# A change to a kernel

A Trainium2 kernel in raw Bass. Each change is traced through the code before it is run; then its result is given, and at the end why.

## The inputs

From the reference program:

~~~python
D_MODEL = 1024
BATCH = 1
SEQ = 256
DEPTH = 2
GRID_W = 64
CTX_LEN = 256
HEAD_DIM = 64
ROPE_BASE = 10000.0
EPS = 1e-6
NEG_INF = -1e30
ATTN_SCALE = HEAD_DIM ** -0.5
Q_BLOCK = 128
CHUNK = 128
A_GROUPS = 4
A_GROUP_DIM = 128
A_WIDTH = A_GROUPS * A_GROUP_DIM
B_HEADS = 4
B_QK_WIDTH = 2 * B_HEADS * HEAD_DIM
B_V_DIM = 2 * HEAD_DIM
B_V_WIDTH = B_HEADS * B_V_DIM
KV_START = 2 * A_WIDTH + B_QK_WIDTH
EVEN_IN = 2 * A_WIDTH + 2 * B_QK_WIDTH + B_V_WIDTH
EVEN_OUT = A_WIDTH + B_V_WIDTH
C_HEADS = 16
C_KV_HEADS = 4
C_GROUP = C_HEADS // C_KV_HEADS
WINDOW = 128
C_Q_WIDTH = C_HEADS * HEAD_DIM
C_KV_WIDTH = C_KV_HEADS * HEAD_DIM
C_IN = C_Q_WIDTH + 2 * C_KV_WIDTH
FFN_HIDDEN = ((8 * D_MODEL + 3 * 256 - 1) // (3 * 256)) * 256
N_EVEN = (DEPTH + 1) // 2
N_ODD = DEPTH // 2
CHUNK_2 = 64
SWA_HEADS = 8
SWA_KV_HEADS = 2
SWA_GROUP = SWA_HEADS // SWA_KV_HEADS
SWA_WINDOW = 128
SWA_WIN_CHUNKS = (SWA_WINDOW + CHUNK_2 - 1) // CHUNK_2
RWKV_HEADS = 4
RWKV_W_RANK = 64
def setup_inputs(seed=0):
    out = dict(first_inputs(seed))
    for name, value in second_inputs(seed + 1).items():
        if name != "x":
            out[name + "_2"] = value
    return out
def setup_inputs(seed=0):
    import zlib
    import numpy as np
    out = dict(_drawn_inputs(seed))
    spreads = {}
    factors = {'norm1_g': 4.962,
     'norm2_g': 4.889,
     'sgu_b': 2.839,
     'diff_lq1': 8.0,
     'diff_lk1': 2.965,
     'diff_lq2': 2.913,
     'diff_subln_g': 6.918,
     'odd_sink': 8.0,
     'swa_sinks_2': 8.0,
     'rwkv_w_up_2': 4.546,
     'rwkv_a0_2': 8.0,
     'rwkv_k_k_2': 6.424,
     'rwkv_k_a_2': 4.824,
     'rwkv_gn_g_2': 5.117,
     'rwkv_gn_b_2': 8.0,
     'gate_bias_2': 4.828,
     'router_b_2': 5.618}
    for name, (base, spread) in spreads.items():
        noise = np.random.default_rng([zlib.crc32(name.encode()), seed]).standard_normal(out[name].shape)
        drawn = base * np.exp(spread * noise) if base else spread * noise
        out[name] = __import__('jax').numpy.asarray(drawn.astype(out[name].dtype))
    for name, factor in factors.items():
        out[name] = (out[name] * factor).astype(out[name].dtype)
    return out
~~~

## The kernel

This version passes the check below. Parts that the changes do not touch are left out, as marked.

~~~python
from contextlib import ExitStack
from itertools import product
import numpy as np
import concourse.bass as bass
from concourse import mybir
F32 = mybir.dt.float32
F32R = mybir.dt.float32r
U32 = mybir.dt.uint32
ALU = mybir.AluOpType
ACT = mybir.ActivationFunctionType
AX_X = mybir.AxisListType.X
P = 128
D = 1024
KD = D // P
T = 256
TC = 256
TT = T + TC
HD = 64
SCALE = HD ** -0.5
FH = 11
# ... lines 21 to 36 stand in the diff
AHEAD = 4
# ... lines 38 to 43 left out
ALPHA = 4.0 ** 0.25
# ... lines 45 to 62 left out
    at, out = 0, {}
# ... lines 64 to 81 left out
    half = j % 32 < 16
# ... lines 83 to 105 left out
    low = (r // 2 == c64 // 2) & (r > c64)
    high = (r // 2 == c64 // 2) & (r < c64)
# ... lines 108 to 157 left out
    assert sum(n for kind, n in order if kind == "gate") == len(PAIRS) * KD
    assert sum(n for kind, n in order if kind == "branch") == len(PAIRS)
    return order
def stream_plan():
    blocks, starts, projections = [], [], []
# ... lines 163 to 171 left out
        for kk in range(KD):
# ... lines 173 to 178 left out
        for kk in range(KD):
# ... lines 180 to 182 left out
        for kk in range(KD):
# ... lines 184 to 206 left out
    for half in range(2):
# ... lines 208 to 216 left out
    for half in range(2):
# ... lines 218 to 224 left out
        for kk in range(KD):
# ... lines 226 to 228 left out
        for kk in range(KD):
# ... lines 230 to 233 left out
        for kind, n in mixer_fill():
# ... lines 235 to 263 left out
def build(nc, stream, experts, params, consts, xin, final_rows, out):
    with ExitStack() as ctx:
        def sb(name, *shape, dt=F32):
            return ctx.enter_context(nc.sbuf_tensor(name, [P, *shape], dt))
        def sem(name):
            return ctx.enter_context(nc.semaphore(name))
# ... lines 270 to 277 left out
        with ExitStack() as late:
            late.enter_context(nc.sbuf_tensor("under_late", [P, (RING + 2 * SPLIT) * CHUNK * P + KD * TT + NPAR + CO["rot"][0]], F32))
            LAST = late.enter_context(nc.sbuf_tensor("LAST", [P, 2, D], F32))
            XEB = late.enter_context(nc.sbuf_tensor("XEB", [P, KD, P], F32))
            HB = late.enter_context(nc.sbuf_tensor("HB", [P, FH, H], F32))
        with ExitStack() as rounding:
            rounding.enter_context(nc.sbuf_tensor("under_rounded", [P, (RING + 2 * SPLIT) * CHUNK * P], F32))
            XR = rounding.enter_context(nc.sbuf_tensor("XR", [P, KD, TT], F32R))
        slots = sb("slots", RING + 2 * SPLIT, CHUNK * P)
        X = sb("X", KD, TT)
# ... lines 288 to 292 left out
        idx8 = sb("idx8", 2, 8, dt=U32)
        with ExitStack() as feed_forward:
            def ffb(name, *shape, dt=F32):
                return feed_forward.enter_context(nc.sbuf_tensor(name, [P, *shape], dt))
            AH, AL = ffb("AH", KD, TT, dt=F32R), ffb("AL", KD, TT, dt=F32R)
            HH, HL = ffb("HH", FH, TT, dt=F32R), ffb("HL", FH, TT, dt=F32R)
            SQ, RS = ffb("SQ", KD, TT), ffb("RS", TT)
            TMP = ffb("TMP", 2, TT)
        with ExitStack() as projecting:
            PH = projecting.enter_context(nc.sbuf_tensor("PH", [P, KD, TT], F32R))
            projecting.enter_context(nc.sbuf_tensor("gap0", [P, 4096], F32))
            CL = projecting.enter_context(nc.sbuf_tensor("CL", [P, KD, TT], F32R))
            CH1 = projecting.enter_context(nc.sbuf_tensor("CH1", [P, KD, T], F32R))
            PL = projecting.enter_context(nc.sbuf_tensor("PL", [P, KD, TT], F32R))
        with ExitStack() as routing:
            def rtb(name, *shape, dt=F32):
# ... lines 309 to 325 stand in the diff
            ZO = ending.enter_context(nc.sbuf_tensor("ZO", [P, 2, D], F32))
# ... lines 327 to 329 left out
        PHN, PLN, CLN = narrow(PH), narrow(PL), narrow(CL)
        EARLY_HI, EARLY_LO = (buffer[:, :, NARROW:NARROW + T + 2] for buffer in (AH, AL))
        SHIFT_COL, GAIN_COL = T, T + 1
        A = sb("A", KD, TT)
        S = sb("S", SCR)
        bank = [ctx.enter_context(nc.psum_tensor(f"bank{i}", [P, 512], F32)) for i in range(8)]
        NORM, ADA = bank[6], bank[7]
# ... lines 337 to 343 left out
        def pr(name, a=0, b=None):
            lo, hi = PO[name]
            return par[:, lo + a:(hi if b is None else lo + b)]
        def cn(name, a=0, b=None):
            lo, hi = CO[name]
# ... lines 349 to 368 left out
        ident, sel8 = cn("ident"), cn("sel8").rearrange("p (e c) -> p e c", e=8)
# ... lines 370 to 427 left out
        IDXF, CWT = small(130, 4), view(RT0, 2, 8)
# ... lines 429 to 437 stand in the diff
            return PLACE_MORE[:, t, rank:rank + 1] if side and rank < 3 else PLACE[:, t, rank:rank + 1]
        def weight_of(i, t):
            rank = TILES[i][1]
# ... lines 441 to 444 left out
            return bank[2 * half + side]
# ... lines 446 to 453 stand in the diff
            return bank[2 * (q % 2) + (1 - side if alone(k) else side)]
# ... lines 455 to 457 left out
        pair_loaded = [sem(f"pair_loaded{i}") for i in range(PAIR_SLOTS)]
        pair_hi, pair_taken, pair_begun = sem("pair_hi"), sem("pair_taken"), sem("pair_begun")
# ... lines 460 to 492 left out
        router_mm, route_tables, slot_mm, slot_kept = sem("router_mm"), sem("route_tables"), sem("slot_mm"), sem("slot_kept")
# ... lines 494 to 500 stand in the diff
        e_down, e_yh, e_yl, e_sum = sem("expert_down"), sem("expert_yh"), sem("expert_yl"), sem("expert_sum")
        place_kept, last_in, z_var, z_root, z_out = sem("place_kept"), sem("last_in"), sem("z_var"), sem("z_root"), sem("z_out")
# ... lines 503 to 569 left out
        def _(sp):
# ... lines 571 to 583 left out
            for n in range(RING, CHUNKS):
                if n == 4 * RING - 1:
                    sp.dma_start(par[:, FIRST_PAR:], params[:, FIRST_PAR:]).then_inc(tables_in, 16)
                    sp.dma_start(con[:, FIRST_CON:], consts[:, FIRST_CON:]).then_inc(tables_in, 16)
                slot_left(n - RING)
                sp.dma_start(ring[:, n % RING, :], stream[n]).then_inc(w_loaded[n % RING], 16)
            def half_left(p):
                k, r = divmod(p, TILE_PAIRS)
                i = next(i for i, _, kind in sides(k) if kind is HALF)
                if r in UNIT_AT:
                    sp.wait_ge(e_unit, unit_count(k, UNIT_AT[r], i))
                elif r == TILE_PAIRS - 1:
# ... lines 596 to 607 stand in the diff
                elif s < RING:
                    for at in (s, s + 1):
                        slot_left(CHUNKS - 1 - (CHUNKS - 1 - at) % RING)
                else:
# ... lines 612 to 625 stand in the diff
                    cols = slice(half * 512, (half + 1) * 512)
                    sp.dma_start(out[t, :, cols], ZO[:, t, cols]).then_inc(out_done, 16)
            sp.wait_ge(out_done, 16 * 4)
        @block.tensor
        def _(pe):
# ... lines 631 to 660 left out
            def split_tile(o, hi, lo, k, fresh=False, hidden=False):
                for kk in range(k):
# ... lines 663 to 668 left out
                    first = n % CHUNK == 0
# ... lines 670 to 951 left out
            def passes(p, at, w, o, hi, lo, start, stop, begins):
                s = split_pair(p) % PAIR_SPLIT
                ins = pe.matmul(o, hi, WHE[:, s, at:at + w], start=start, stop=False)
                if begins:
# ... lines 956 to 961 stand in the diff
                pe.matmul(bank[5][:, 0:P], ONES[:, :], BEFORE[:, :], start=True, stop=True).then_inc(slot_mm, 1)
                rw = pr("router_w").rearrange("p (k e) -> p k e", k=KD)
                for kk in range(KD):
# ... lines 965 to 1009 stand in the diff
                    for t in range(2):
                        ins = pe.matmul(b[:, c * count * P:(c + 1) * count * P], src[:, t, at:at + P],
# ... lines 1012 to 1028 stand in the diff
                for t in range(2):
                    ins = pe.matmul(b[:, T:T + 1], PICK[:, t, i % 2, :].bitcast(F32), weight_of(i, t), start=t == 0, stop=t == 1)
                ins.then_inc(e_spread, 1)
# ... lines 1032 to 1090 left out
            def pair_step(k, r, i, side, kind):
                p, q = TILE_PAIRS * k + r, min(r // 4, UNITS - 1)
                if r < 22:
                    per = 2 if q < UNITS - 1 else 4
# ... lines 1095 to 1118 stand in the diff
                            pe.wait_ge(e_hl, units_to(k, q - 2))
                    elif r >= 22:
                        for b in (2 * r - 44, 2 * r - 43):
                            if b == 0 and alone(k):
                                pe.wait_ge(e_hidden, units_to(k, UNITS - 2))
                            if b == 0 and not alone(k):
                                pe.wait_ge(e_hl, units_to(k, UNITS - 2))
# ... lines 1126 to 1132 stand in the diff
                        pe.wait_ge(pair_loaded[p % PAIR_SLOTS], 16 * (p // PAIR_SLOTS + 1))
                    for i, side, kind in sides(k):
                        if kind is FULL or alone(k):
                            pair_step(k, r, i, side, kind)
                            if side == 0 and not alone(k):
                                for n in gathers_at(k, r):
                                    gather(hosted, n)
# ... lines 1140 to 1149 stand in the diff
                    if r == last_turn(k):
                        hidden_turned(k, UNITS - 1)
# ... lines 1152 to 1156 left out
                    if r == 29 and k + 1 < len(ROUNDS):
                        for i, _, _ in sides(k + 1):
# ... lines 1159 to 1169 stand in the diff
                if early is None:
# ... lines 1171 to 1434 left out
        def _(act):
            st = dict(u=0, a=0, t=0, g=0, tmp=0, c=0, h=0, ada=0, p=0, pair=0, early=0)
            def f(o, i, fn, **kw):
                return nc.scalar.activation(o, i, fn, **kw)
# ... lines 1439 to 1648 left out
            def pairs_to(upto):
                while st["pair"] < upto:
                    s = st["pair"]
                    p = pair_of(s)
                    act.wait_ge(pair_loaded[p % PAIR_SLOTS], 16 * (p // PAIR_SLOTS + 1))
                    if s >= PAIR_SPLIT:
                        act.wait_ge(pair_begun, s - PAIR_SPLIT + 2)
                    f(WHE[:, s % PAIR_SPLIT, :], pair(p), ACT.Copy).then_inc(pair_hi, 1)
                    st["pair"] += 1
            def gathered(g, n):
                count = GATHERS[g][1]
                act.wait_ge(e_gathered, gathered_units(g) + n + 1)
                blocks = 4 // count
                at = blocks * (n % (2 * count))
                f((XEH if n < 2 * count else XEL)[:, at:at + blocks, 0:count, :],
                  gathered_bank(g, n)[:, :].rearrange("p (a b c) -> p a b c", a=blocks, b=count), ACT.Copy).then_inc(e_xe, 1)
# ... lines 1665 to 1671 left out
            def hidden_silu(k, q):
                for i, side, kind in sides(k):
                    w = P if kind is HALF else unit_width(q)
                    act.wait_ge(e_unit, unit_count(k, q, i))
                    f(hidden_slot(q, side)[:, 0:w], unit_bank(q, side)[:, 0:w], ACT.Silu).then_inc(e_silu, 1)
            def weighted_high(k, half):
                for i, side, kind in sides(k):
                    w = T if kind is HALF else 512
                    act.wait_ge(e_kept, i + 1)
# ... lines 1681 to 1686 stand in the diff
                    if r in UNIT_AT:
                        hidden_silu(k, UNIT_AT[r])
                    if r in turned_at(k):
                        hidden_high(k, turned_at(k)[r])
                    if r == last_turn(k):
                        hidden_high(k, UNITS - 1)
                    for n in gathers_at(k, r):
                        gathered(HOSTED[k], n)
                    if r == 27:
# ... lines 1696 to 1711 stand in the diff
                    f(ROOT[:, t:t + 1], MOMENTS[:, t, 1:2], ACT.Sqrt, bias=pr("eps5_scaled")).then_inc(z_root, 1)
            act.wait_ge(cond_in, 16)
            act.wait_ge(rows_clear, 1)
            f(cs[:, 6:6 + 8 * KD].rearrange("p (k i) -> p k i", i=8)[:, :, 0:2], pr("cvec").rearrange("p (k i) -> p k i", i=2),
              ACT.Silu).then_inc(silu_c, 1)
# ... lines 1717 to 1815 left out
        def _(dve):
            V = nc.vector
            st = dict(u=0, a=0, g=0, tmp=0, chain=0, c=0, h=0, p=0, pair=0)
            def link(ins):
                st["chain"] += 1
                ins.then_inc(dve_chain, 1)
                dve.wait_ge(dve_chain, st["chain"])
# ... lines 1823 to 2092 left out
            def low_to(upto):
                while st["c"] < min(upto, CHUNKS):
                    c, s = st["c"], split_index(st["c"])
                    dve.wait_ge(w_hi, s + 1)
                    V.tensor_tensor(WL[:, s % SPLIT, :], ring[:, c % RING, :], WH[:, s % SPLIT, :].bitcast(F32),
                                    ALU.subtract).then_inc(w_taken, 1)
                    st["c"] += 1
            def hidden_low(q, tt):
                dve.wait_ge(h_hi, st["h"] + q + 1)
                hh, hl = (HH, HL) if tt == TT else (HHN, HLN)
# ... lines 2103 to 2109 stand in the diff
                V.tensor_copy(LGT[0:8, :], bank[6][0:8, 0:T]).then_inc(router_kept, 1)
# ... lines 2111 to 2133 left out
            def rank():
# ... lines 2135 to 2138 left out
                V.tensor_copy(IDXS[:, :], idx8[:, 0, :]).then_inc(ranked, 1)
# ... lines 2140 to 2146 left out
                ins.then_inc(ranks_ready, 1)
# ... lines 2148 to 2155 stand in the diff
                for t in range(2):
                    if TILES[i][3] is FULL:
                        ins = V.tensor_scalar(PICK[:, t, i % 2, :], SLOT[:, :], place(i, t), None, ALU.is_equal)
                    else:
                        for g in range(2):
                            ins = V.tensor_scalar(PICK[:, t, i % 2, g * H:(g + 1) * H], SLOT[:, 0:H], place(i, t), None,
                                                  ALU.is_equal)
                ins.then_inc(e_pick, 1)
            def pairs_to(upto):
                while st["pair"] < upto:
                    s = st["pair"]
                    dve.wait_ge(pair_hi, s + 1)
                    V.tensor_tensor(WLE[:, s % PAIR_SPLIT, :], pair(pair_of(s)), WHE[:, s % PAIR_SPLIT, :].bitcast(F32),
                                    ALU.subtract).then_inc(pair_taken, 1)
                    st["pair"] += 1
            def weights():
                dve.wait_ge(top_e, 1)
                link(V.tensor_scalar(EE[:, 2:4], EE[:, 0:2], 1.0, None, ALU.add))
                link(V.reciprocal(EE[:, 4:6], EE[:, 2:4]))
                link(V.tensor_tensor(EE[:, 6:8], EE[:, 4:6], EE[:, 0:2], ALU.mult))
                for t in range(2):
                    V.tensor_scalar(OH[:, 0, :], IDXS[:, :], IDXF[:, 2 * t:2 * t + 1], EE[:, 4 + t:5 + t],
                                    ALU.is_equal, ALU.mult)
# ... lines 2179 to 2193 stand in the diff
                V.scalar_tensor_tensor(PLACE[:, 0, :], KEPT[:, 0:8], 1.0, MASK[:, 0, :], ALU.add, ALU.mult)
# ... lines 2195 to 2208 stand in the diff
                if TILES[i][3] is FULL:
                    V.tensor_copy(CE[:, i % 4, :], b[:, 0:T])
                else:
                    for g in range(2):
                        V.tensor_scalar(CE[:, half_slot(i, g), :], b[:, 0:T], cn("blk64")[:, g * H:g * H + 1], None, ALU.mult)
                V.tensor_scalar(WEIGHT[:, i % 4:i % 4 + 1], b[:, T:T + 1], 1.0 / ALPHA, None, ALU.mult).then_inc(e_kept, 1)
# ... lines 2215 to 2233 left out
            def weighted_low(k, half):
                for i, side, kind in sides(k):
                    w = T if kind is HALF else 512
                    cols = slice(half * w, (half + 1) * w)
                    dve.wait_ge(e_yh, down_count(k, half, i))
# ... lines 2239 to 2273 stand in the diff
                            token_stats(0, t)
                weighted_low(k, 1)
            def token_stats(half, t):
                dve.wait_ge(e_sum, 2 * half + t + 1)
                return V.bn_stats(STATS[:, 2 * t + half, :], bank[4 + 2 * half + t][:, :])
# ... lines 2279 to 2285 stand in the diff
                dve.wait_ge(last_in, 16)
# ... lines 2287 to 2752 left out
FIRST_EXPERT = FFN_START[6]
# ... lines 2754 to 2759 left out
def read_count(c):
    return sum(min(c + 1, hi) - lo + (c >= hi) for lo, hi in WHOLE if lo <= c)
# ... lines 2762 to 2767 stand in the diff
    return TURNED_AT if alone(k) else TURNED_SOONER
def tiles_of(k):
# ... lines 2770 to 2775 stand in the diff
    return [(i, side, kind) for i, (n, _, side, kind) in enumerate(TILES) if n == k]
# ... lines 2777 to 2787 left out
def gathers_at(k, r):
    if k not in HOSTED:
        return ()
    units = 4 * GATHERS[HOSTED[k]][1]
    if alone(k):
        return (r - 24,) if 24 <= r < 24 + units else ()
    return (2 * (r - 23), 2 * (r - 23) + 1) if 23 <= r < 27 else ()
def host_of(g):
    return next(k for k, hosted in HOSTED.items() if hosted == g)
# ... lines 2797 to 2803 stand in the diff
def pair_of(s):
    n, r = divmod(s, TILE_PAIRS)
# ... lines 2806 to 2810 left out
def split_limit(k, ahead):
    rounds = split_rounds()
    if k not in rounds:
        return TILE_PAIRS * sum(n < k for n in rounds)
    at = TILE_PAIRS * rounds.index(k)
    stretch = TILE_PAIRS if k + 1 not in rounds else ahead
    return at + min(ahead, stretch)
def half_slot(i, g):
    return i % 4 if g == 0 else 4 + i // 8
def gathered_units(g):
# ... lines 2821 to 2828 stand in the diff
def split_index(c):
    return c - sum(hi - lo for lo, hi in WHOLE if lo < c)
def kernel(**inputs):
# ... lines 2832 to 2852 left out
    def put(name, v):
        lo, hi = PO[name]
# ... lines 2855 to 2884 left out
        lo, hi = PO[f"fbias_{l}"]
# ... lines 2886 to 2890 left out
    experts = stream[FIRST_EXPERT:].reshape(-1, 2, P, CHUNK * P).transpose(0, 2, 1, 3).reshape(-1, P, 2 * CHUNK * P)
# ... lines 2892 to 2900 left out
~~~

## The check

Each version is built for the chip and then run in the instruction-level simulator with its race detector on. The run must end, and the outputs must be finite and agree with the reference within bounds. A version can fail by a data race, a semaphore race, a deadlock, NaN or inf, wrong values, a read of memory that it has not written, or a refusal by the build. The simulator fills memory that was never written with NaN and refuses most reads of bytes that still belong to an earlier tile.

## Change 1, to the kernel above

~~~diff
--- before.py
+++ after.py
@@ -21,16 +21,17 @@
 HID = 2 * FH * P
 EXPERTS = 8
 FULL, HALF = "full", "half"
-ROUNDS = ((0, (FULL, FULL)), (1, (FULL, FULL)), (2, (FULL, HALF)), (3, (FULL,)), (4, (FULL,)), (5, (FULL,)), (6, (FULL,)), (7, (HALF,)))
+ROUNDS = ((0, ()), (1, ()), (2, (FULL, HALF)), (3, (FULL,)), (4, (FULL,)), (5, (FULL,)), (6, (FULL,)), (7, (HALF,)))
 TILES = [(k, rank, 1 if kind is HALF else n, kind) for k, (rank, kinds) in enumerate(ROUNDS) for n, kind in enumerate(kinds)]
-HOSTED = {0: 1, 1: 2, 2: 3, 4: 4, 6: 5}
+HOSTED = {1: 0, 2: 1, 4: 2, 6: 3}
 H = P // 2
 UNITS = 6
 TILE_PAIRS = 33
 PAIR_SLOTS = 11
 PAIR_SPLIT = 4
 PAIRS_AHEAD = 3
-GATHERS = ((0, 2), (2, 2), (4, 2), (6, 2), (8, 2), (10, 1))
+GATHERS = ((0, 2), (2, 2), (4, 2), (6, 1))
+TOKEN_ROUNDS = 2
 CHUNK = 4
 RING = 11
 SPLIT = 6
@@ -309,17 +310,18 @@
                 return routing.enter_context(nc.sbuf_tensor(name, [P, *shape], dt))
             WHE, WLE = rtb("WHE", PAIR_SPLIT, 2 * CHUNK * P, dt=F32R), rtb("WLE", PAIR_SPLIT, 2 * CHUNK * P, dt=F32R)
             XTH, XTL = rtb("XTH", 2, D, dt=F32R), rtb("XTL", 2, D, dt=F32R)
+            rtb("apart", 32)
             XEH, XEL = rtb("XEH", KD, 2, P, dt=F32R), rtb("XEL", KD, 2, P, dt=F32R)
             HEH, HEL = rtb("HEH", 2, FH, P, dt=F32R), rtb("HEL", 2, FH, P, dt=F32R)
             HE, CE = rtb("HE", 4, 2 * P), rtb("CE", 6, T, dt=F32R)
-            rtb("under_router", 25728 - 24576)
+            rtb("under_router", 25728 - 24576 - 32)
             BEFORE, ONES, SLOT = rtb("BEFORE", P), rtb("ONES", P), rtb("SLOT", P)
             PICK = rtb("PICK", 2, 2, P, dt=F32R)
             MASK, PLACE = rtb("MASK", 2, EXPERTS), rtb("PLACE", 2, EXPERTS)
             PLACE_MORE = rtb("PLACE_MORE", 2, 3)
             RANKED, IDXS = rtb("RANKED", EXPERTS), rtb("IDXS", EXPERTS)
-            WEIGHT = rtb("WEIGHT", 4)
-            SAME, KEPT, COUNT = rtb("SAME", P, dt=F32R), rtb("KEPT", 32), rtb("COUNT", EXPERTS)
+            WEIGHT, SHARE = rtb("WEIGHT", 4), rtb("SHARE", 2, TOKEN_ROUNDS)
+            KEPT, COUNT = rtb("KEPT", 32), rtb("COUNT", EXPERTS)
             STATS, MOMENTS, ROOT = rtb("STATS", 4, 6), rtb("MOMENTS", 2, 2), rtb("ROOT", 2)
         with ExitStack() as ending:
             ending.enter_context(nc.sbuf_tensor("under_tokens", [P, 2 * KD * TT], F32))
@@ -429,9 +431,23 @@
         OH, LGT = view(RT0 + 320, 2, 8), view(RT0 + 384, T)
         def pair(p):
             return slots[:, pair_slot(p):pair_slot(p) + 2, :].rearrange("p a b -> p (a b)")
+        def token_bank(q, value, n):
+            count = unit_width(q) // P
+            return bank[4 * (1 - q % 2) + count * value + n][:, 0:T]
+        def token_down_bank(k, half, t):
+            return bank[2 - 2 * half + t if k == 0 or half == 0 else 4 + t]
+        def token_hidden(q, n):
+            return HE[:, 2 * (q % 2) + n, :]
+        def token_rows(x, kk):
+            return x[:, kk, :, :].rearrange("p a b -> p (a b)")
+        def token_sum(t, half):
+            at = 2 * (2 * half + t)
+            return X[:, at:at + 2, T:TT]
+        def by_halves(b):
+            return b.rearrange("p (a b) -> p a b", a=2)
         def gathered_bank(g, n):
-            if g == 0:
-                return bank[n % 2]
+            if over_tokens(host_of(g)):
+                return bank[6 + n % 2]
             return bank[(1, 3)[n % 2]] if alone(host_of(g)) else bank[2 + n % 2]
         def place(i, t):
             _, rank, side, _ = TILES[i]
@@ -446,8 +462,7 @@
         def hidden_slot(q, side):
             return HE[:, 2 * (q % 2) + side, :]
         def spread_bank(i):
-            j = i - first_tile(TILES[i][0])
-            return bank[j if i >= 2 else 2 + j]
+            return bank[i - first_tile(TILES[i][0])]
         def unit_width(q):
             return 2 * P if q < UNITS - 1 else P
         def turned_bank(k, q, side):
@@ -494,7 +509,11 @@
         mask_ready, count_mm, ranked, ranks_ready = sem("mask_ready"), sem("count_mm"), sem("ranked"), sem("ranks_ready")
         place_mm, mix_ready, e_xb = sem("place_mm"), sem("mix_ready"), sem("expert_xb")
         x_turned, xt_hi, xt_lo = sem("x_turned"), sem("xt_hi"), sem("xt_lo")
-        e_pick, e_gathered, e_xe, e_xl = (sem(f"expert_{n}") for n in ("pick", "gathered", "xe", "xl"))
+        e_pick, e_gathered, e_xe = (sem(f"expert_{n}") for n in ("pick", "gathered", "xe"))
+        t_xh, t_xl, t_down, t_kept = sem("token_xh"), sem("token_xl"), sem("token_down"), sem("token_kept")
+        t_begun = sem("token_sum_begun")
+        t_unit, t_silu, t_hidden = sem("token_unit"), sem("token_silu"), sem("token_hidden")
+        t_hh, t_hl = sem("token_hh"), sem("token_hl")
         e_spread, e_kept = sem("expert_spread"), sem("expert_kept")
         e_unit, e_silu, e_hidden = sem("expert_unit"), sem("expert_silu"), sem("expert_hidden")
         e_turned, e_hh, e_hl = sem("expert_turned"), sem("expert_hh"), sem("expert_hl")
@@ -596,12 +615,11 @@
                     sp.wait_ge(e_down, down_count(k, 1, i))
                 else:
                     sp.wait_ge(pair_read, half_read(p))
-            which = []
             for p in range(TILE_PAIRS * EXPERTS):
                 s = pair_slot(p)
                 if p >= PAIR_SLOTS:
                     left = p - PAIR_SLOTS
-                    if FULL in kinds_of(left):
+                    if left // TILE_PAIRS in split_rounds():
                         sp.wait_ge(pair_taken, split_pair(left) + 1)
                     if HALF in kinds_of(left):
                         half_left(left)
@@ -612,14 +630,15 @@
                     sp.wait_ge(n_mean, 3)
                 if p == 0:
                     sp.wait_ge(ranked, 1)
-                    which = [nc.values_load(idx8[0:1, 0, j:j + 1], engines=[mybir.EngineType.SP], min_val=0,
-                                            max_val=EXPERTS - 1,
-                                            skip_runtime_bounds_check_because="an index of one of the eight experts")
-                             for j in range(EXPERTS)]
                 k, r = divmod(p, TILE_PAIRS)
+                if r == 0:
+                    rank = ROUNDS[k][0]
+                    which = nc.values_load(idx8[0:1, 0, rank:rank + 1], engines=[mybir.EngineType.SP], min_val=0,
+                                           max_val=EXPERTS - 1,
+                                           skip_runtime_bounds_check_because="an index of one of the eight experts")
                 if k == 1 and r == 0:
                     sp.dma_start(LAST[:, :, :], final_rows).then_inc(last_in, 16)
-                sp.dma_start(pair(p), experts[bass.ds(which[ROUNDS[k][0]] * TILE_PAIRS + r, 1)]).then_inc(pair_loaded[p % PAIR_SLOTS], 16)
+                sp.dma_start(pair(p), experts[bass.ds(which * TILE_PAIRS + r, 1)]).then_inc(pair_loaded[p % PAIR_SLOTS], 16)
             for t in range(2):
                 for half in range(2):
                     sp.wait_ge(z_out, 2 * t + half + 1)
@@ -956,6 +975,11 @@
                     ins.then_inc(pair_begun, 1)
                 pe.matmul(o, lo, WHE[:, s, at:at + w], start=False, stop=False)
                 return pe.matmul(o, hi, WLE[:, s, at:at + w], start=False, stop=stop)
+            def turn_x(n):
+                t, dh = divmod(n, 2)
+                for c in range(4):
+                    ins = pe.transpose(bank[n][:, c * P:(c + 1) * P], X[:, 4 * dh + c, t * P:(t + 1) * P], ident)
+                ins.then_inc(x_turned, 1)
             def dispatch():
                 pe.wait_ge(gemm_free, st["u"])
                 pe.wait_ge(route_tables, 2)
@@ -965,45 +989,37 @@
                     pe.wait_ge(n_out, 2 * KD + kk + 1)
                     ins = pe.matmul(bank[6][0:EXPERTS, 0:T], rw[:, kk, :], X[:, kk, 0:T], start=kk == 0, stop=kk == KD - 1)
                 ins.then_inc(router_mm, 1)
-                def turn_x(t, dh):
-                    for c in range(4):
-                        ins = pe.transpose(bank[2 + 2 * t + dh][:, c * P:(c + 1) * P], X[:, 4 * dh + c, t * P:(t + 1) * P], ident)
-                    ins.then_inc(x_turned, 1)
-                turn_x(0, 0)
+                turn_x(0)
                 pe.wait_ge(router_kept, 1)
                 for t in range(2):
                     ins = pe.transpose(bank[7][:, 8 * t:8 * t + 8], LGT[0:8, t * P:(t + 1) * P], ident[0:8, 0:8])
                 ins.then_inc(router_turned, 1)
-                turn_x(0, 1)
-                turn_x(1, 0)
-                pe.wait_ge(slot_kept, 1)
-                turn_x(1, 1)
+                turn_x(1)
                 pe.wait_ge(mask_ready, 1)
                 for t in range(2):
                     ins = pe.matmul(bank[6][:, 0:EXPERTS], ONES[:, :], MASK[:, t, :], start=t == 0, stop=t == 1)
                 ins.then_inc(count_mm, 1)
+                turn_x(2)
                 pe.wait_ge(ranks_ready, 1)
                 pe.matmul(bank[6][:, 0:16], BEFORE[:, :], MASK[:, :, :].rearrange("p a b -> p (a b)"), start=True, stop=True)
                 pe.matmul(bank[6][:, 16:24], ONES[:, :], MASK[:, 0, :], start=True, stop=True).then_inc(place_mm, 1)
+                turn_x(3)
+                pe.wait_ge(slot_kept, 1)
+                pe.wait_ge(place_kept, 1)
             def gather(g, n):
                 first, count = GATHERS[g]
                 b, blocks = gathered_bank(g, n), 4 // count
                 if n == 0:
                     pe.wait_ge(e_pick, first + count)
-                if g == 0:
-                    if n == 0:
-                        pe.wait_ge(xt_hi, 4)
-                    if n == 4:
-                        pe.wait_ge(xt_lo, 4)
-                    if 2 <= n < 6:
-                        pe.wait_ge(e_xe, n - 1)
-                    elif n >= 6:
-                        pe.wait_ge(e_xl, n - 5)
+                if n < 2 and over_tokens(host_of(g)):
+                    pe.wait_ge(xt_hi, 4)
+                    pe.wait_ge(xt_lo, 4)
+                    pe.wait_ge(t_hl, UNITS * (host_of(g) + 1))
                 elif n < 2:
                     k = host_of(g)
                     pe.wait_ge(e_hl, units_to(k, UNITS - 2 if alone(k) and n == 0 else UNITS - 1))
                 else:
-                    pe.wait_ge(e_xe, moved_units(g) + n - 1)
+                    pe.wait_ge(e_xe, gathered_units(g) + n - 1)
                 src = XTH if n < 2 * count else XTL
                 for c in range(blocks):
                     at = (blocks * (n % (2 * count)) + c) * P
@@ -1012,17 +1028,16 @@
                                         PICK[:, t, 0:count, :].rearrange("p a b -> p (a b)"), start=t == 0, stop=t == 1)
                 ins.then_inc(e_gathered, 1)
             def own_sums():
+                pe.wait_ge(t_kept, 4 * TOKEN_ROUNDS)
                 for half, t in product(range(2), range(2)):
-                    for src in (XTH, XTL):
-                        pe.matmul(bank[4 + 2 * half + t][:, :], SAME[:, :], src[:, t, half * 512:(half + 1) * 512],
-                                  start=src is XTH, stop=False)
+                    pe.matmul(by_halves(bank[4 + 2 * half + t][:, :]), ident, token_sum(t, half), start=True, stop=False)
             def spread(i):
-                if i < 2:
-                    pe.wait_ge(mix_ready, 1)
+                k = TILES[i][0] - 1
+                if over_tokens(k):
+                    pe.wait_ge(t_hl, UNITS * (k + 1))
                 else:
-                    k = TILES[i][0] - 1
                     pe.wait_ge(e_yl, 2 * first_tile(k) + tiles_of(k))
-                    pe.wait_ge(e_pick, i + 1)
+                pe.wait_ge(e_pick, i + 1)
                 b = spread_bank(i)
                 for t in range(2):
                     pe.transpose(b[:, t * P:(t + 1) * P], PICK[:, t, i % 2, :].bitcast(F32), ident)
@@ -1095,24 +1110,67 @@
                     unit_pair(k, p, q, range((r - 4 * q) * per, (r - 4 * q + 1) * per), i, side, kind)
                 else:
                     down_pair(k, p, (2 * r - 44, 2 * r - 43), i, side, kind)
+            def token_unit(k, p, q, kks):
+                s, w = split_pair(p) % PAIR_SPLIT, 2 * unit_width(q)
+                for kk in kks:
+                    if k == 0 and q == 0:
+                        pe.wait_ge(t_xl, kk + 1)
+                    hi, lo = token_rows(XEH, kk), token_rows(XEL, kk)
+                    for value, n in product(range(2), range(unit_width(q) // P)):
+                        at = kk * w % 1024 + value * unit_width(q) + n * P
+                        o, wh, wl = token_bank(q, value, n), WHE[:, s, at:at + P], WLE[:, s, at:at + P]
+                        ins = pe.matmul(o, wh, hi, start=kk == 0, stop=False)
+                        if kk == kks[0] and value == 0 and n == 0:
+                            ins.then_inc(pair_begun, 1)
+                        pe.matmul(o, wh, lo, start=False, stop=False)
+                        ins = pe.matmul(o, wl, hi, start=False, stop=kk == KD - 1)
+                if kks[-1] == KD - 1:
+                    ins.then_inc(t_unit, 1)
+            def token_down(k, p, blocks):
+                for b in blocks:
+                    half, f = divmod(b, FH)
+                    if half == 0 and f % 2 == 0:
+                        pe.wait_ge(t_hl, UNITS * k + f // 2 + 1)
+                    for t in range(2):
+                        ins = passes(p, b % 2 * 512, 512, token_down_bank(k, half, t)[:, :], HEH[:, t, f, :], HEL[:, t, f, :],
+                                     f == 0, f == FH - 1, t == 0 and b == blocks[0])
+                        if f == FH - 1:
+                            ins.then_inc(t_down, 1)
+            def token_round(k):
+                for r in range(TILE_PAIRS):
+                    p, q = TILE_PAIRS * k + r, min(r // 4, UNITS - 1)
+                    if r == 4 * q and UNITS * k + q >= 2:
+                        pe.wait_ge(t_hl, UNITS * k + q - 1)
+                    if k == 0 and r == 4:
+                        pe.wait_ge(t_begun, 4)
+                    if k and r == 4:
+                        pe.wait_ge(t_kept, 4 * k)
+                    pe.wait_ge(pair_taken, split_pair(p) + 1)
+                    if r < 22:
+                        per = 2 if q < UNITS - 1 else 4
+                        token_unit(k, p, q, range((r - 4 * q) * per, (r - 4 * q + 1) * per))
+                    else:
+                        token_down(k, p, (2 * r - 44, 2 * r - 43))
+                    for n in gathers_at(k, r):
+                        gather(HOSTED[k], n)
+                    if r == 29:
+                        for i, _, _ in sides(k + 1):
+                            spread(i)
             def expert_round(k):
                 hosted = HOSTED.get(k)
                 for r in range(TILE_PAIRS):
                     p = TILE_PAIRS * k + r
                     q = min(r // 4, UNITS - 1)
                     if r == 0:
-                        pe.wait_ge(e_xe, moved_units(gather_of(first_tile(k)) + 1))
-                        if k == 0:
-                            pe.wait_ge(e_xl, 4)
+                        pe.wait_ge(e_xe, gathered_units(gather_of(first_tile(k)) + 1))
+                        pe.wait_ge(e_kept, first_tile(k + 1))
+                        if over_tokens(k - 1):
+                            pe.wait_ge(t_kept, 4 * k - 2)
                         else:
-                            pe.wait_ge(e_kept, first_tile(k + 1))
                             pe.wait_ge(e_yl, 2 * first_tile(k - 1) + tiles_of(k - 1))
                         if HALF in ROUNDS[k][1]:
                             pe.wait_ge(e_xb, sum(HALF in kinds for _, kinds in ROUNDS[:k + 1]))
-                    elif r == 4:
-                        if k == 0:
-                            pe.wait_ge(e_kept, 2)
-                    elif r < 22 and r == 4 * q:
+                    elif 4 < r < 22 and r == 4 * q:
                         if alone(k):
                             pe.wait_ge(e_hidden, units_to(k, q - 2))
                         else:
@@ -1126,7 +1184,7 @@
                             if b < FH and b % 2 == 0:
                                 pe.wait_ge(e_hl, units_to(k, b // 2))
                             if b == FH and hosted and not alone(k):
-                                pe.wait_ge(e_xe, moved_units(hosted + 1))
+                                pe.wait_ge(e_xe, gathered_units(hosted + 1))
                     if FULL in ROUNDS[k][1]:
                         pe.wait_ge(pair_taken, split_pair(p) + 1)
                     else:
@@ -1140,10 +1198,9 @@
                         else:
                             for n in HALF_STEPS.get(r, ()):
                                 pair_step(k, n, i, side, kind)
-                    if k == 0 and r == 2:
-                        spread(0)
-                        spread(1)
-                    if r == 3 and k:
+                    if r == 6 and over_tokens(k - 1):
+                        own_sums()
+                    if r == 3 and not over_tokens(k - 1):
                         back_to_tokens(k - 1)
                     if r in turned_at(k):
                         hidden_turned(k, turned_at(k)[r])
@@ -1159,11 +1216,11 @@
                             spread(i)
             def experts():
                 dispatch()
-                for n in range(8):
-                    gather(0, n)
-                own_sums()
                 for k in range(len(ROUNDS)):
-                    expert_round(k)
+                    if over_tokens(k):
+                        token_round(k)
+                    else:
+                        expert_round(k)
                 back_to_tokens(len(ROUNDS) - 1, (1,))
             def ffn_part(tt, ni=None, early=None):
                 ah, al, hh, hl = (AH, AL, HH, HL) if tt == TT else (AHN, ALN, HHN, HLN)
@@ -1681,6 +1738,31 @@
                     act.wait_ge(e_down, down_count(k, half, i))
                     f(YEH[:, i % 2, half * w:(half + 1) * w], down_bank(half, side)[:, 0:w], ACT.Copy,
                       scale=WEIGHT[:, i % 4:i % 4 + 1]).then_inc(e_yh, 1)
+            def tokens_high(n):
+                act.wait_ge(x_turned, n + 1)
+                f(XTH[:, n // 2, n % 2 * 512:(n % 2 + 1) * 512], bank[n][:, :], ACT.Copy).then_inc(xt_hi, 1)
+            def token_silu(k, q):
+                act.wait_ge(t_unit, UNITS * k + q + 1)
+                for n in range(unit_width(q) // P):
+                    ins = f(token_hidden(q, n), token_bank(q, 0, n), ACT.Silu)
+                ins.then_inc(t_silu, 1)
+            def token_high(k, q):
+                act.wait_ge(t_hidden, UNITS * k + q + 1)
+                for n in range(unit_width(q) // P):
+                    ins = f(HEH[:, :, 2 * q + n, :], token_hidden(q, n).rearrange("p (a b) -> p a b", a=2), ACT.Copy)
+                ins.then_inc(t_hh, 1)
+            def token_round(k):
+                for r in range(TILE_PAIRS):
+                    pairs_to(split_limit(k, r + 1 + PAIRS_AHEAD))
+                    if r in UNIT_AT:
+                        token_silu(k, UNIT_AT[r])
+                    if r in SPLIT_AT:
+                        token_high(k, SPLIT_AT[r])
+                    if k == 0 and r == 0:
+                        for n in range(4):
+                            f(token_sum(n // 2, n % 2), by_halves(bank[n][:, :]), ACT.Copy).then_inc(t_begun, 1)
+                    for n in gathers_at(k, r):
+                        gathered(HOSTED[k], n)
             def expert_round(k):
                 for r in range(TILE_PAIRS):
                     pairs_to(split_limit(k, r + 1 + PAIRS_AHEAD))
@@ -1696,16 +1778,18 @@
                         weighted_high(k, 0)
                 weighted_high(k, 1)
             def experts():
+                for j in range(KD):
+                    f(token_rows(XEH, j), SQ[:, j, 0:T], ACT.Identity, bias=pr("ln1b_1", j, j + 1)).then_inc(t_xh, 1)
                 for n in range(4):
-                    act.wait_ge(x_turned, n + 1)
-                    f(XTH[:, n // 2, n % 2 * 512:(n % 2 + 1) * 512], bank[2 + n][:, :], ACT.Copy).then_inc(xt_hi, 1)
+                    tokens_high(n)
                 act.wait_ge(top_v, 1)
                 f(EE[:, 0:2], EE[:, 0:2], ACT.Exp).then_inc(top_e, 1)
                 f(small(160, 1), pr("eps6"), ACT.Silu)
-                for n in range(4):
-                    gathered(0, n)
                 for k in range(len(ROUNDS)):
-                    expert_round(k)
+                    if over_tokens(k):
+                        token_round(k)
+                    else:
+                        expert_round(k)
                 f(small(160, 1), pr("eps6"), ACT.Sqrt)
                 for t in range(2):
                     act.wait_ge(z_var, t + 1)
@@ -2103,7 +2187,6 @@
                 V.tensor_tensor(hl[:, q, 0:tt], TMP[:, q % 2, 0:tt], hh[:, q, 0:tt].bitcast(F32), ALU.subtract).then_inc(h_lo, 1)
             def numbered():
                 dve.wait_ge(slot_mm, 1)
-                V.tensor_copy(SAME[:, :], ident)
                 V.tensor_scalar(SLOT[:, :], bank[5][:, 0:P], 1.0, None, ALU.add).then_inc(slot_kept, 1)
             def choose():
                 dve.wait_ge(router_mm, 1)
@@ -2148,8 +2231,9 @@
             def tokens_low(n):
                 dve.wait_ge(xt_hi, n + 1)
                 at = slice(n % 2 * 512, (n % 2 + 1) * 512)
-                V.tensor_tensor(XTL[:, n // 2, at], bank[2 + n][:, :], XTH[:, n // 2, at].bitcast(F32),
-                                ALU.subtract).then_inc(xt_lo, 1)
+                dve.wait_ge(t_begun, n + 1)
+                low, high = (by_halves(x[:, n // 2, at]) for x in (XTL, XTH))
+                V.tensor_tensor(low, token_sum(n // 2, n % 2), high.bitcast(F32), ALU.subtract).then_inc(xt_lo, 1)
             def pick(i):
                 if i >= 2:
                     dve.wait_ge(e_spread, i - 1)
@@ -2179,15 +2263,71 @@
                     link(V.tensor_scalar(OH[:, 1, :], IDXS[:, :], IDXF[:, 2 * t + 1:2 * t + 2], EE[:, 6 + t:7 + t],
                                          ALU.is_equal, ALU.mult))
                     ins = V.tensor_tensor(CWT[:, t, :], OH[:, 0, :], OH[:, 1, :], ALU.add)
-                    if t == 0:
-                        link(ins)
-                ins.then_inc(mix_ready, 1)
+                    link(ins)
+                V.tensor_scalar(SHARE[:, :, :], CWT[:, :, 0:TOKEN_ROUNDS], 1.0 / ALPHA, None, ALU.mult).then_inc(mix_ready, 1)
+            def rows_low(j):
+                dve.wait_ge(t_xh, j + 1)
+                V.tensor_tensor(token_rows(XEL, j), X[:, j, 0:T], token_rows(XEH, j).bitcast(F32), ALU.subtract).then_inc(t_xl, 1)
+            def token_product(k, q):
+                dve.wait_ge(t_silu, UNITS * k + q + 1)
+                for n in range(unit_width(q) // P):
+                    ins = V.tensor_tensor(token_hidden(q, n), token_hidden(q, n), token_bank(q, 1, n), ALU.mult)
+                ins.then_inc(t_hidden, 1)
+            def token_low(k, q):
+                dve.wait_ge(t_hh, UNITS * k + q + 1)
+                for n in range(unit_width(q) // P):
+                    high = HEH[:, :, 2 * q + n, :].bitcast(F32)
+                    ins = V.tensor_tensor(HEL[:, :, 2 * q + n, :], token_hidden(q, n).rearrange("p (a b) -> p a b", a=2), high,
+                                          ALU.subtract)
+                ins.then_inc(t_hl, 1)
+            def token_kept(k, half):
+                dve.wait_ge(mix_ready, 1)
+                for t in range(2):
+                    dve.wait_ge(t_down, 4 * k + 2 * half + t + 1)
+                    if k:
+                        dve.wait_ge(t_kept, 4 * (k - 1) + 2 * half + t + 1)
+                    else:
+                        dve.wait_ge(t_begun, 2 * t + half + 1)
+                    V.scalar_tensor_tensor(token_sum(t, half), by_halves(token_down_bank(k, half, t)[:, :]), SHARE[:, t, k:k + 1],
+                                           token_sum(t, half), ALU.mult, ALU.add).then_inc(t_kept, 1)
+            def token_round(k):
+                for r in range(TILE_PAIRS):
+                    pairs_to(split_limit(k, r + 1 + PAIRS_AHEAD))
+                    if k == 0 and r == 5:
+                        for n in range(4):
+                            tokens_low(n)
+                        weights()
+                    if r in UNIT_AT:
+                        token_product(k, UNIT_AT[r])
+                    if r in SPLIT_AT:
+                        token_low(k, SPLIT_AT[r])
+                    if r == 5:
+                        picks(k)
+                    if r == 28:
+                        token_kept(k, 0)
+                        following_rows(k)
+                    if r == 29:
+                        for i, _, _ in sides(k + 1):
+                            spread_kept(i)
+                token_kept(k, 1)
+            def picks(k):
+                if k in HOSTED:
+                    first, count = GATHERS[HOSTED[k]]
+                    for i in range(first, first + count):
+                        pick(i)
+            def following_rows(k):
+                for i, _, kind in sides(k + 1):
+                    if kind is HALF:
+                        dve.wait_ge(e_xe, gathered_units(HOSTED[k] + 1))
+                        V.tensor_tensor(XEB[:, :, :], XEH[:, :, i % 2, :].bitcast(F32), XEL[:, :, i % 2, :].bitcast(F32),
+                                        ALU.add).then_inc(e_xb, 1)
             def dispatch():
                 numbered()
                 choose()
-                tokens_low(0)
+                rows_low(0)
                 rank()
-                tokens_low(1)
+                for j in range(1, 4):
+                    rows_low(j)
                 dve.wait_ge(place_mm, 1)
                 V.tensor_copy(KEPT[:, 0:24], bank[6][:, 0:24]).then_inc(place_kept, 1)
                 dve.wait_ge(place_kept, 1)
@@ -2195,14 +2335,8 @@
                 link(V.scalar_tensor_tensor(PLACE[:, 1, :], KEPT[:, 8:16], 1.0, KEPT[:, 16:24], ALU.add, ALU.add))
                 link(V.tensor_tensor(PLACE[:, 1, :], PLACE[:, 1, :], MASK[:, 1, :], ALU.mult))
                 link(V.tensor_scalar(PLACE_MORE[:, :, :], PLACE[:, :, 0:3], -float(P), None, ALU.add))
-                pick(0)
-                pick(1)
-                tokens_low(2)
-                tokens_low(3)
-                for n in range(4, 8):
-                    dve.wait_ge(e_gathered, n + 1)
-                    V.tensor_copy(XEL[:, 2 * n - 8:2 * n - 6, :, :].rearrange("p a b c -> p (a b c)"),
-                                  gathered_bank(0, n)[:, :]).then_inc(e_xl, 1)
+                for j in range(4, KD):
+                    rows_low(j)
             def spread_kept(i):
                 dve.wait_ge(e_spread, i + 1)
                 b = spread_bank(i)
@@ -2239,35 +2373,22 @@
                     V.scalar_tensor_tensor(YEL[:, i % 2, cols], down_bank(half, side)[:, 0:w], WEIGHT[:, i % 4:i % 4 + 1],
                                            YEH[:, i % 2, cols].bitcast(F32), ALU.mult, ALU.subtract).then_inc(e_yl, 1)
             def expert_round(k):
-                following = sides(k + 1) if k + 1 < len(ROUNDS) else []
                 for r in range(TILE_PAIRS):
-                    if k == 0 and r == 0:
-                        pairs_to(3)
-                        weights()
                     pairs_to(split_limit(k, r + 1 + PAIRS_AHEAD))
-                    if k == 0 and r == 2:
-                        spread_kept(0)
-                        spread_kept(1)
                     if r in UNIT_AT:
                         hidden_product(k, UNIT_AT[r])
                     if r in turned_at(k):
                         expert_hidden_low(k, turned_at(k)[r])
-                    if r == 5 and k in HOSTED:
-                        first, count = GATHERS[HOSTED[k]]
-                        for i in range(first, first + count):
-                            pick(i)
+                    if r == 5:
+                        picks(k)
                     if r == last_turn(k):
                         expert_hidden_low(k, UNITS - 1)
                     if r == 27:
                         weighted_low(k, 0)
                     if r == 28:
-                        for i, _, kind in following:
-                            if kind is HALF:
-                                dve.wait_ge(e_xe, moved_units(HOSTED[k] + 1))
-                                V.tensor_tensor(XEB[:, :, :], XEH[:, :, i % 2, :].bitcast(F32), XEL[:, :, i % 2, :].bitcast(F32),
-                                                ALU.add).then_inc(e_xb, 1)
+                        following_rows(k)
                     if r == 29:
-                        for i, _, _ in following:
+                        for i, _, _ in sides(k + 1):
                             spread_kept(i)
                     if r == 31 and k == len(ROUNDS) - 1:
                         for t in range(2):
@@ -2279,7 +2400,10 @@
             def experts():
                 dispatch()
                 for k in range(len(ROUNDS)):
-                    expert_round(k)
+                    if over_tokens(k):
+                        token_round(k)
+                    else:
+                        expert_round(k)
                 for t in range(2):
                     link(token_stats(1, t))
                     V.bn_aggr(MOMENTS[:, t, :], STATS[:, 2 * t:2 * t + 2, :].rearrange("p a b -> p (a b)")).then_inc(z_var, 1)
@@ -2762,6 +2886,7 @@
 HALF_STEPS = {3: range(0, 4), 7: range(4, 8), 11: range(8, 12), 15: range(12, 16), 19: range(16, 20), 21: (20, 21),
               24: (22, 23, 24), 27: (25, 26, 27), 30: (28, 29, 30), 32: (31, 32)}
 UNIT_AT = {3: 0, 7: 1, 11: 2, 15: 3, 19: 4, 21: 5}
+SPLIT_AT = {4: 0, 8: 1, 12: 2, 16: 3, 20: 4, 22: 5}
 TURNED_AT = {5: 0, 9: 1, 13: 2, 17: 3, 21: 4}
 TURNED_SOONER = {5: 0, 9: 1, 13: 2, 17: 3, 20: 4}
 def turned_at(k):
@@ -2770,6 +2895,8 @@
     return len(ROUNDS[k][1])
 def alone(k):
     return tiles_of(k) == 1
+def over_tokens(k):
+    return tiles_of(k) == 0
 def first_tile(k):
     return sum(tiles_of(n) for n in range(k))
 def sides(k):
@@ -2797,7 +2924,7 @@
 def kinds_of(p):
     return ROUNDS[p // TILE_PAIRS][1]
 def split_rounds():
-    return [k for k, (_, kinds) in enumerate(ROUNDS) if FULL in kinds]
+    return [k for k, (_, kinds) in enumerate(ROUNDS) if FULL in kinds or over_tokens(k)]
 def split_pair(p):
     k, r = divmod(p, TILE_PAIRS)
     return TILE_PAIRS * split_rounds().index(k) + r
@@ -2821,8 +2948,6 @@
     return sum(4 * count for _, count in GATHERS[:g])
 def gather_of(i):
     return next(g for g, (first, count) in enumerate(GATHERS) if first <= i < first + count)
-def moved_units(g):
-    return gathered_units(g) - (4 if g else 0)
 def pair_slot(p):
     s = 2 * (p % PAIR_SLOTS)
     return s if s < RING - 1 else s + 1
~~~

### Trace

**Step 1. The hunks in order.**
- Constants: rounds 0 and 1 lose their tiles. `HOSTED`, `GATHERS` and `TOKEN_ROUNDS` follow.
- Buffers: `apart` of 32 words is added and `under_router` loses 32. `SAME` goes and `SHARE` comes.
- Bank helpers: `token_bank`, `token_down_bank`, `token_sum` (context columns of `X`). Gather banks 6 and 7 serve a token round; `spread_bank` changes.
- Semaphores: ten `t_*` are added and `e_xl` is removed.
- SP: the slot test uses `split_rounds()`; the expert index is loaded once per round.
- PE: `turn_x` uses banks 0-3; dispatch order changes; gather waits, `own_sums`, `spread`, `token_unit`, `token_down`, `token_round` and `expert_round` waits.
- ACT and DVE: matching token rounds, `rows_low`, `tokens_low` from `X`, `picks`, `following_rows`.
- Helpers: `SPLIT_AT` and `over_tokens` arrive, `moved_units` goes.

**Step 2. Layout.** In words per partition: WHE 0-4096, WLE to 8192, XTH to 10240, XTL to 12288, `apart` to 12320, XEH to 14368, XEL to 16416, HEH to 19232, HEL to 22048, HE to 23072, CE to 24608, `under_router` (1120) to 25728. The router tables stay at 25728. `SAME` frees 128 and `SHARE` costs 4, so space shrinks.

SQ lies at 4096+4096+5632+5632 = 19456 to 23552. ACT reads SQ while writing XEH at 12320-14368: disjoint. HEL and HE overlie SQ. HE is first written by ACT's later `token_silu`, behind its wait for `t_unit`, which PE raises only after waiting `t_xl` at 8, itself behind `t_xh` on the SQ reads; and HEL is written by DVE only after `t_hh`, later still on ACT. Both follow the SQ reads.

**Step 3. First rows.** `f(token_rows(XEH, j), SQ[:, j, 0:T], ACT.Identity, ...)` has no printed wait in front. The code writing SQ and `n_out` is left out, so whether ACT already knows SQ is complete cannot be read. `rows_low` forms `X - XEH` after `t_xh`, so high plus low equals X. PE waits `t_xl` at kk+1 for round 0, q=0. DVE supplies all eight in `dispatch` before its round 0, so this is no cycle.

**Step 4. Dispatch banks.** `turn_x(n)` fills banks 0-3. Bank 5 holds the slot product, 6 the router products, 7 the turned logits. Round 0, q=0 writes banks 4-7. `slot_kept` covers 5, `place_kept` covers 6, and bank 7's reader should precede `mask_ready` (its lines are partly omitted). Is `place_kept` reachable? DVE reaches it after `rank` and `rows_low(1..3)`, needing `t_xh` and `place_mm`, both issued earlier. Closed.

Banks 0-3 are read twice by ACT: `tokens_high`, then the `t_begun` copies. PE's r=4 (q=1, banks 0-3) waits `t_begun` at 4. DVE's `tokens_low` reads the SBUF copy instead.

**Step 5. Unit banks by hand.** Even q: 4-7. q=1,3: 0-3. q=5: count is 1, so banks 0 and 1. PE waits `t_hl` at 6k+q-1, meaning unit q-2 has been multiplied and split.
- k=0, q=5: `t_hl` 4, so q=3 is clear.
- k=1, q=0: 5, q=4 of round 0.
- k=1, q=1: 6, and `t_kept` 4.

HE slots follow the same parity, under the same waits.

**Step 6. Down banks.** Round 0 half 0 uses 2,3 from r=22; q=3 released them. Half 1 uses 0,1 from block 11 at r=27; block 10 already waited `t_hl` 6, so q=5's reads of 0,1 are done. Round 1 half 0 uses 2,3; half 1 uses 4,5, released by `t_hl` 11 at f=8. `t_down` rises t=0 then t=1 per half, matching 4k+2·half+t+1. HEH is rewritten in round 1 only after `t_unit` of that round. The Trainium skill's TensorE page states matmuls complete in program order, so the old down reads are finished.

**Step 7. Could the round-1 gather hang?** At r=23, `gather(0,0)` waits `t_hl` 12, which needs DVE's `token_low(1,5)` at r=22. Before that, DVE runs `pairs_to` up to s=58 and ACT needs `pair_begun` ≥ 56. PE has begun pair 56 (r=23) before the gather, which is a count of 57. Satisfied. `t_hidden` 12 comes from r=21. At r=24, n=2 waits `e_xe` 1; ACT at r=23 needs `pair_begun` 57, reached. No cycle.

Banks 6 and 7 were last read for q=4, covered by `t_hl` 12. XEH's overwrite follows `e_gathered`, behind the unit reads on PE.

**Step 8. Pair accounting.** `pair_begun` rises once per pair: in `token_unit` at `kk == kks[0]`, value 0, n 0; in `token_down` at t=0, first block. kks gives 4×2 = 8 steps, and q=5 gives 2×4. Offsets: w=512 yields 0 and 512; w=256 yields 0..768. `split_rounds()` includes 0 and 1, so SP, ACT and DVE agree.

**Step 9. Spread and round 2.** `spread(0)` and `spread(1)` at r=29 use banks 0,1 after `t_hl` 12; DVE's `pick` at r=5 precedes. Weights are earlier on DVE, with `link` on both CWT writes, so `e_pick` covers the dropped `mix_ready` wait. Round 2, r=0 waits `e_xe` 8, `e_kept` 2, `t_kept` 6: banks 0-3 are clear. Branch r==4 held only k==0 work before; `4 < r` keeps that.

`own_sums` at r=6 waits `t_kept` 8, which DVE gives at the end of round 1, so banks 4,5 are clear; 6,7 are clear by `e_xe` 8. `back_to_tokens(2)` follows at round 3, r=3, accumulating afterwards. Whether any left-out expert helper uses banks 4-7 is not visible, but the old `own_sums` held partial sums there throughout.

**Step 10. Token sums.** `token_sum` uses X pairs 0-7 in columns 256-511, four areas of two. ACT starts them, DVE waits `t_begun` 2t+half+1, and round 1 waits its own earlier `t_kept`. SHARE carries 1/ALPHA like WEIGHT, so identity plus later tiles gives the same total. `scalar_tensor_tensor` takes one PSUM tensor, which is legal. Earlier readers of the context columns are in left-out lines.

**Step 11. Renumbered tiles.** Tiles 0,1 in round 2, then 2..6. `half_slot(1,1)` and `half_slot(6,1)` are both 4. Tile 1's use in `back_to_tokens(2)` precedes `spread(6)` on PE, and DVE waits `e_spread` 7. Gathers serve tiles 0-1, 2-3, 4-5, 6 from rounds 1, 2, 4, 6, each before use. Rank 2 fills at most 512/3 ≈ 170 places, under 192.

**Step 12. Late index load.** `values_load(idx8[...rank...])` now occurs in later rounds. LAST, XEB and HB start at the rotation constants; the constants' total size is left out, so an overlap with `idx8` cannot be excluded. Nine extra semaphores have no printed total either.

**Step 13. Weighing.** No printed line produces a fault. The riskiest new access is the reuse of banks 0-3 while the turned tokens still sit there; `pe.wait_ge(t_begun, 4)` closes it. Remaining doubt is the unseen SQ ordering and `idx8`'s lifetime. The forecast is a pass.

Verdict before the run: it passes the check (chance of passing: 77 in 100).

### Result

The version passed the check. It also gave the right result on a Trainium2 chip.

## Why change 1 passed

A near version failed with a data race:

~~~text
PsumBankConflict: PSUM bank conflict (core 0): DVE READ(bank0) and the earlier Activation READ(bank0) both use PSUM bank 0, partitions 0-31, and nothing orders them: the earlier instruction is Activation instruction #1429 and engine DVE is only synchronized with Activation instructions through #1428.
Prior Instruction I-23936 : ACT Activation out=[dt.float32@X_set+256:[[4096, 128], [512, 2], [1, 256]]] in=[dt.float32@bank0_set:[[512, 128], [1, 512]], 0, 1, 0] func=ActivationFunctionType.Copy  update:S[token_sum_begun]++1
[cut]
~~~

From that version to this one (the hunks that bear on the fault; 3 others are left out):

~~~diff
--- before.py
+++ after.py
@@ -1013,4 +1013,6 @@
                     pe.wait_ge(e_pick, first + count)
                 if n < 2 and over_tokens(host_of(g)):
+                    pe.wait_ge(xt_hi, 4)
+                    pe.wait_ge(xt_lo, 4)
                     pe.wait_ge(t_hl, UNITS * (host_of(g) + 1))
                 elif n < 2:
@@ -1142,5 +1144,4 @@
                     if k == 0 and r == 4:
                         pe.wait_ge(t_begun, 4)
-                        pe.wait_ge(xt_lo, 4)
                     if k and r == 4:
                         pe.wait_ge(t_kept, 4 * k)
@@ -2231,6 +2232,7 @@
                 dve.wait_ge(xt_hi, n + 1)
                 at = slice(n % 2 * 512, (n % 2 + 1) * 512)
-                V.tensor_tensor(XTL[:, n // 2, at], bank[n][:, :], XTH[:, n // 2, at].bitcast(F32),
-                                ALU.subtract).then_inc(xt_lo, 1)
+                dve.wait_ge(t_begun, n + 1)
+                low, high = (by_halves(x[:, n // 2, at]) for x in (XTL, XTH))
+                V.tensor_tensor(low, token_sum(n // 2, n % 2), high.bitcast(F32), ALU.subtract).then_inc(xt_lo, 1)
             def pick(i):
                 if i >= 2:
@@ -2287,13 +2289,12 @@
                     else:
                         dve.wait_ge(t_begun, 2 * t + half + 1)
-                    V.scalar_tensor_tensor(token_sum(t, half), by_halves(token_down_bank(k, half, t)), SHARE[:, t, k:k + 1],
+                    V.scalar_tensor_tensor(token_sum(t, half), by_halves(token_down_bank(k, half, t)[:, :]), SHARE[:, t, k:k + 1],
                                            token_sum(t, half), ALU.mult, ALU.add).then_inc(t_kept, 1)
             def token_round(k):
                 for r in range(TILE_PAIRS):
                     pairs_to(split_limit(k, r + 1 + PAIRS_AHEAD))
-                    if k == 0 and r == 0:
+                    if k == 0 and r == 5:
                         for n in range(4):
                             tokens_low(n)
-                    if k == 0 and r == 5:
                         weights()
                     if r in UNIT_AT:
~~~

The fragile place is banks 0-3, where `turn_x` leaves the turned tokens. ACT reads each bank twice: in `tokens_high`, then in the `t_begun` copies. In the near version DVE's `tokens_low` read `bank[n][:, :]` after only `xt_hi`, which orders it behind the first ACT read and not the second.

The message fits. The prior instruction is the ACT copy into X+256, updating `token_sum_begun`, from bank 0; DVE is synchronized only through #1428, one short of #1429. The DVE instruction is not named; it is likely `tokens_low(0)`, since the other DVE reads of bank 0 come after a wait that covers the copy.

Here `dve.wait_ge(t_begun, n + 1)` stands before a subtraction that reads `token_sum(n // 2, n % 2)` in SBUF, so DVE no longer reads those banks in that step. PE's r=4 reuse then needs only `t_begun` at 4: ACT is FIFO, so both ACT reads are over. The `xt_lo` wait moves to `gather`, where XTL is consumed. `tokens_low` (r=5) is over before `token_kept` (r=28) changes the sums: DVE waits `t_down`, which PE raises only after waiting on later DVE increments of `pair_taken` and `t_hl`.

The rule that two engines may not use one bank and quadrant unordered, reads against reads included, is in the message and the PSUM page of the Trainium skill.

The trace in hindsight. The forecast was right. Step 4 decided it: "DVE's `tokens_low` reads the SBUF copy instead". It did not say that two unordered reads of one bank already conflict, and step 13 credited only PE's `pe.wait_ge(t_begun, 4)`, which guards overwriting and not that pair.

Recounted: the layout ends at 25728, `pair_begun` needs 56 against 57, `e_xe` 8, `t_kept` 6, and both `half_slot` values 4. Step 2 passes over CE at 23072-24608, which also meets SQ's end at 23552.

Steps 3, 4 (bank 7's reader), 9, 10 and 12 rested in part on left-out lines. The pass settles, for these inputs, the SQ ordering, `idx8`'s lifetime and the semaphore total.

To carry over. When a change adds a second engine's read of a PSUM bank that another engine still reads, check for a semaphore between the two reads, or that one of them takes an SBUF copy after its completion count.
